# A change to a kernel

A Trainium2 kernel in raw Bass. Each change is traced through the code before it is run; then its result is given, and at the end why.

## The inputs

From the reference program:

~~~python
D_MODEL = 2048
BATCH = 1
SEQ = 256
DEPTH = 1
DEC_BATCH = 8
DEC_SEQ = 1
PAST_LEN = 2048
PAGE_SIZE = 128
MIX_WIDTH = D_MODEL
GLA_WIDTH = MIX_WIDTH // 2
RWKV_WIDTH = MIX_WIDTH - GLA_WIDTH
GLA_HEADS = 4
GLA_DV = GLA_WIDTH // GLA_HEADS
GLA_DK = GLA_DV // 2
GLA_KEY_WIDTH = GLA_HEADS * GLA_DK
GLA_GATE_RANK = 16
GLA_GATE_NORMALIZER = 16.0
GLA_CHUNK = 64
RWKV_HEAD = 64
RWKV_HEADS = RWKV_WIDTH // RWKV_HEAD
RWKV_W_RANK = 64
RWKV_A_RANK = 64
RWKV_G_RANK = 128
GLA_SPLITS = (GLA_KEY_WIDTH, GLA_KEY_WIDTH, GLA_WIDTH, GLA_GATE_RANK, GLA_WIDTH)
RWKV_SPLITS = (RWKV_WIDTH, RWKV_W_RANK, RWKV_WIDTH, RWKV_WIDTH, RWKV_A_RANK, RWKV_G_RANK)
GLA_COLS = sum(GLA_SPLITS)
RWKV_COLS = sum(RWKV_SPLITS)
IN_COLS = GLA_COLS + RWKV_COLS
N_GROUPS = 4
EXPERTS_PER_GROUP = 8
TOP_K_IN_GROUP = 2
EXPERT_FF = 512
NORM_EPS = 1e-6
GLA_NORM_EPS = 1e-5
RWKV_GN_EPS = 64e-5
kernel_name = 'hymba_gla_rwkv7_hmoe_adaln'
~~~

The reference program's inputs, by name, type and shape:

~~~text
x_prompt: float32 [1, 256, 2048]
x_sample: float32 [8, 1, 2048]
state_gla: float32 [1, 8, 4, 128, 256]
state_rwkv: float32 [1, 8, 16, 64, 64]
state_shift: float32 [1, 8, 3328]
c_prompt: float32 [1, 2048]
c_sample: float32 [8, 2048]
w_ada: float32 [1, 2048, 12288]
b_ada: float32 [1, 12288]
norm_mix: float32 [1, 2048]
norm_ffn: float32 [1, 2048]
w_in: float32 [1, 2048, 6416]
gla_gate_w2: float32 [1, 16, 512]
gla_gate_b: float32 [1, 512]
gla_norm: float32 [1, 256]
rwkv_mu: float32 [1, 3328]
rwkv_w0: float32 [1, 1024]
rwkv_w2: float32 [1, 64, 1024]
rwkv_a0: float32 [1, 1024]
rwkv_a2: float32 [1, 64, 1024]
rwkv_g2: float32 [1, 128, 1024]
rwkv_k_k: float32 [1, 1024]
rwkv_k_a: float32 [1, 1024]
rwkv_r_k: float32 [1, 16, 64]
rwkv_gn_w: float32 [1, 1024]
rwkv_gn_b: float32 [1, 1024]
w_out: float32 [1, 2048, 2048]
w_router_group: float32 [1, 2048, 4]
w_router_expert: float32 [1, 2048, 32]
w_exp_gate: float32 [1, 4, 8, 2048, 512]
w_exp_up: float32 [1, 4, 8, 2048, 512]
w_exp_down: float32 [1, 4, 8, 512, 2048]
norm_final: float32 [2048]
w_ada_final: float32 [2048, 4096]
b_ada_final: float32 [4096]
~~~

## The kernel

This version passes the check below. Parts that the changes do not touch are left out, as marked.

~~~python
from contextlib import ExitStack
import numpy as np
import concourse.bass as bass
from concourse import mybir
F32 = mybir.dt.float32
F32R = mybir.dt.float32r
I32 = mybir.dt.int32
ALU = mybir.AluOpType
ACT = mybir.ActivationFunctionType
AX = mybir.AxisListType
P = 128
D = 2048
KD = D // P
NP_ = 256
NS = 8
NT = NP_ + NS
TC = NP_ // P
COND = 1 + NS
CPAD = 32
BANK = 512
GLA_H, GLA_DK, GLA_DV = 4, 128, 256
GATE_RANK = 16
RH, RD = 16, 64
NPAIR = RH // 2
CH = 64
NCH = NP_ // CH
RCOLS = 3328
GCOLS = 3088
NG, NE, FF = 4, 8, 512
NEXP = NG * NE
# ... lines 31 to 33 left out
RING = 4096
MIX_SLOTS, MOE_SLOTS = 4, 6
STEPS = 6
NPAIRS = NEXP // 2
EPS, GLA_EPS, GN_EPS = 1e-6, 1e-5, 64e-5
HALF_E = float(np.exp(-0.5))
TQ, TK, TV, TOG, TR, TK7, TV7, TWA, TG7, TGL, NTILE = 0, 4, 8, 16, 24, 32, 40, 48, 49, 50, 51
# ... lines 41 to 43 left out
V_W0, V_A0, V_KK, V_KA, V_RK, V_GW, V_GBI, V_END = 208, 216, 224, 232, 240, 248, 256, 264
M_SH1, M_SC1, M_GT1, M_SH2, M_SC2, M_GT2, M_SHF, M_SCF = range(8)
def hymba_layer(nc, x_prompt, x_sample, state_gla, state_rwkv, state_shift, c_prompt, c_sample,
# ... lines 47 to 52 left out
    with ctx:
        sems = {}
        def S(name):
            if name not in sems:
                sems[name] = ctx.enter_context(nc.semaphore(name))
            return sems[name]
        ONCE = {
            "pe_step": (
                "cT_ps vec_ps shs_ps gl_ps gz_ps vs_ps kd_ps ks_ps gst_ps os_ps gn_ps kn_ps sv_ps sh_rows_ps shx_ps shw_ps "
                "sr_ps ys_ps lg_ps lgt_ps hsx_ps rk_ps rs_ps_end rss_ps "),
            "act_step": (
                "c_silu gl_hi g_ln eg kd_e vs_evac kd_evac ks_evac gst_evac gates_act "
                "gos_evac gla_sq kk_sq gla_root kn_root rate sv_w gla_moved sv_rest sv_evac sh_rows_ev sr_evac ms_root "
                "lg_evac rt_e1 rt_e2 sq_s rs_root rss_root "),
            "dve_step": (
                "c_zeroed cT_ready vecs_ready h_low gl_lo shs_ready x_kept gl_ready g_z g_log kd kk_raw gla_ms "
                "gla_inv gla_done kn_inv cw ka kk_done ck_zero shx_ready shw_ready x_back y_all ms_ready rs_mid "
                "rt_d1 rt_d2 routed cap_ready shs_in_ready x2_s u_s sqs_ready sqs_wide rs_sum rss_sum rs_tok rss_tok "),
        }
        def once(name):
            for sem, steps in ONCE.items():
                if name in steps.split():
                    return S(sem), steps.split().index(name) + 1
            raise KeyError(name)
        def sb(name, cols, rows=P, dt=F32):
            return ctx.enter_context(nc.sbuf_tensor(name, [rows, cols], dt))
        sizes = (("ring", (MOE_SLOTS - 1) * RING + KD * NT), ("ht", KD * NT), ("g2", 1024), ("pj", NTILE * NT))
        with ExitStack() as parts:
            ring_r, ht_r, g2_r, pj_r = (parts.enter_context(nc.sbuf_tensor(f"{name}_parts", [P, cols], F32R))
                                  for name, cols in sizes)
        ring, ht_flat, g2, pj_flat = (sb(name, cols) for name, cols in sizes)
        ta = ring[:, MIX_SLOTS * RING:MOE_SLOTS * RING]
        tb = ring[:, 2 * RING:MIX_SLOTS * RING]
        xt_flat = sb("xt", KD * NT)
        xt = xt_flat[:].rearrange("p (k n) -> p k n", n=NT)
        ht = ht_flat[:].rearrange("p (k n) -> p k n", n=NT)
        pj = pj_flat[:].rearrange("p (k n) -> p k n", n=NT)
        mod = sb("mod", 8 * KD * COND)[:].rearrange("p (s k n) -> p s k n", s=8, n=COND)
        vecs = sb("vecs", V_END)
        ident = sb("ident", P)
        ones = sb("ones", P)
        bones = sb("bones", P)
# ... lines 95 to 111 left out
        pb = [ctx.enter_context(nc.psum_tensor(f"pb{i}", [P, BANK], F32)) for i in range(8)]
# ... lines 113 to 115 left out
        w_hi = ring_r[:, MIX_SLOTS * RING:(MIX_SLOTS + 1) * RING].rearrange("p (m k c) -> p m k c", m=2, c=P)
# ... lines 117 to 153 left out
        ra, bonus, rb = (tiles8(pj_flat[:, i * W8:(i + 1) * W8]) for i in range(3))
# ... lines 155 to 159 left out
        sv_row = ht_flat[0:48, 2112:3136]
        wc = misc[:, 768:800].rearrange("p (t c) -> p t c", c=NCH)
        y8 = ht[:, 8:16, :]
        W_RT = [(k, pj_flat[:, (TWA if k < 7 else TGL) * NT + k % 7 * 36:(TWA if k < 7 else TGL) * NT + (k % 7 + 1) * 36])
                for k in range(14)] + [(k, rstd[:, (k - 14) * 36:(k - 13) * 36]) for k in (14, 15)]
        w_rt = [at for _, at in W_RT]
# ... lines 166 to 172 stand in the diff
        st, v_t, b_t, k_t = (s3[:, i * 512:(i + 1) * 512].rearrange("p (j n) -> p j n", n=CH) for i in range(4))
# ... lines 174 to 180 left out
        sr_new = pm
        SI = 8
        rs = [tb[:, 6400 + i * 512:6912 + i * 512].rearrange("p (i j) -> p i j", j=RD) for i in range(2)]
        rt = tb[:, 7424:7936].rearrange("p (i j) -> p i j", j=RD)
        sa_row, y_row = misc[:, 800:808], misc[:, 864:928]
        at = [0]
# ... lines 187 to 201 left out
        sg = room(FF)
        sg_in_rows = sg.rearrange("p (r c) -> p c r", c=FF // P)
        hid_t = room(FF).rearrange("p (c s) -> p c s", s=P)
# ... lines 205 to 213 left out
        pwt = g2_r[:, 0:NT]
# ... lines 215 to 218 left out
        eight = misc[:, 384:392]
# ... lines 220 to 234 left out
        def weight_tile(mem, s, m):
            return mem[:, s * RING:(s + 1) * RING].rearrange("p (k c) -> p k c", c=256)[:, :, m * P:(m + 1) * P]
# ... lines 237 to 241 left out
        IN_TILES = 50
        GLA_TILES = 24
        IN_DEST = [*range(24), TWA, TG7, *range(TK7, TK7 + 8), *range(TR, TR + 8), *range(TV7, TV7 + 8)]
# ... lines 245 to 258 left out
        def out_slot(i):
            return OUT_SLOTS[i % 4]
# ... lines 261 to 275 left out
        GATHER_BANKS = (7, 0, 1, 7)
# ... lines 277 to 281 left out
        EARLY = 2 * KD
# ... lines 283 to 291 stand in the diff
        END_ACT = (1, 3, 5)
        def y_end(b):
            if b < 8:
                cols = slice((b // 2) * BANK, (b // 2 + 1) * BANK)
# ... lines 296 to 304 left out
        def _(sp):
            def ada_load(sec):
                src = ada_src(sec)
# ... lines 308 to 351 left out
            def ada_load2(weights, sec, at, peeled=0, pieces=range(PIECES)):
                for i in pieces:
# ... lines 354 to 359 left out
                    src = weights[:, bass.ds(at * D, D)].rearrange("(k p) c -> p k c", p=P)
# ... lines 361 to 364 left out
            for tile, part, col, width in SHIFT_PARTS:
                at = tile * P + part
# ... lines 367 to 390 left out
            def expert_load(pair, step, freed=None):
                for q in range(2):
# ... lines 393 to 400 left out
                    src = w[0].rearrange("g e a b -> (g e) a b")[bass.ds(pair * 2 + q, 1)]
                    if step < 4:
                        src = src.rearrange("o (p k) f -> p (o k) f", p=P)[:, 8 * half:8 * half + 8, :]
                    else:
                        src = src.rearrange("o (p k) f -> p (o k) f", p=P)[:, 2 * half:2 * half + 2, :]
# ... lines 406 to 433 left out
        def _(pool):
# ... lines 435 to 452 left out
            for tile, part, col, width in SHIFT_PARTS:
                at = tile * P + part
# ... lines 455 to 497 left out
            pool.tensor_copy(gla_to.rearrange("p (h d) -> p h d", d=P),
                             ident[0:GLA_H, 0:GLA_H].unsqueeze(2).to_broadcast([GLA_H, GLA_H, P])).then_inc(S("consts"), 1)
            pool.wait_ge(S("state_out"), 16)
            pool.wait_ge(S("ki_ps"), 8)
            pool.dma_start(g2[:], rwkv_g2[0]).then_inc(S("late_in"), 16)
            pool.wait_ge(S("rs_evac"), 16)
            for first, last in ((0, 7), (7, 14), (14, 16)):
                at = (pj_flat[:, TWA * NT:TWA * NT + 252], pj_flat[:, TGL * NT:TGL * NT + 252], rstd[:, 0:72])[first // 7]
                at = at.rearrange("p (k c) -> p k c", c=NG + NEXP)
                rows = slice(first * P, last * P)
                pool.dma_start(at[:, :, 0:NG], w_router_group[0, rows].rearrange("(k p) c -> p k c", p=P))\
                    .then_inc(S("rt_in"), 16)
# ... lines 510 to 521 stand in the diff
            def over_j(x):
                return x.unsqueeze(2).to_broadcast([P, SI, RD])
            state_in = state_rwkv[0].rearrange("b h i j -> (b h) i j")
            state_out = sr_sample[0].rearrange("b h i j -> (b h) i j")
# ... lines 526 to 532 left out
            for n in range(RD // SI):
# ... lines 534 to 547 left out
                pool.dma_start(state_out[:, rows, :], s_).then_inc(S("rs_out"), 16)
                rs_link(pool.tensor_tensor(rt, s_, over_i(vr), ALU.mult))
                sum_keys(rt)
                pool.tensor_copy(y_row[:, rows].unsqueeze(2), rt[:, :, 0:1]).then_inc(S("ys_row"), 1)
                pool.wait_ge(S("ys_row"), n + 1)
                if n + 2 < RD // SI:
                    pool.wait_ge(S("rs_out"), (n + 1) * 16)
                    pool.dma_start(s_, state_in[:, (n + 2) * SI:(n + 3) * SI, :]).then_inc(S(f"rs_in{n % 2}"), 16)
            pool.wait_ge(S("ck_v"), 3 * NCH)
            pool.wait_ge(S("bonus_ev"), NCH + 1)
            pool.dma_start(x_again, x_prompt[0].rearrange("(c p) d -> p c d", p=P)).then_inc(S("late_in"), 16)
            pool.wait_ge(S("rs_out"), 16 * RD // SI)
            pool.wait_ge(*once("sr_evac"))
            for h in range(2):
# ... lines 562 to 574 stand in the diff
                            allow_small_or_imprecise_dtypes=True))
            rlink(pool.memset(slot_no[:, :, 0:NS], -4096.0))
            rlink(pool.iota(eight, pattern=[[1, NE]], base=0, channel_multiplier=0, allow_small_or_imprecise_dtypes=True))
            rlink(pool.memset(own_slot, 0.0))
            rlink(pool.tensor_copy(own_slot.rearrange("p (a s) -> p a s", a=2)[:, :, 0:NS], ident[0:NS, 0:NS].unsqueeze(1).to_broadcast([NS, 2, NS])))
            for k in range(KD):
# ... lines 581 to 583 left out
                if k == 0:
                    pool.wait_ge(S("ck_y"), 2 * NCH)
# ... lines 586 to 600 left out
        def _(act):
# ... lines 602 to 612 left out
            for g, group in enumerate(rows):
                at = 0
# ... lines 615 to 628 left out
            def square(sem, out, in_):
                act.activation(out, in_, ACT.Square).then_inc(S(sem), 1)
            def root(n):
# ... lines 632 to 660 left out
                act.copy(w_hi[:, t % 2], weight_tile(ring, in_slot(t), t % 2)).then_inc(S("w_hi"), 1)
            def evac(t):
                act.wait_ge(S("in_ps"), t + 1)
                src, d = pb[t % 2][:, 0:NT], IN_DEST[t]
# ... lines 665 to 789 left out
            def rate_out(first, n):
                for i in range(first, first + n):
                    t = i % 8
                    act.wait_ge(S("rs_ps"), i + 1)
                    dst, at = ((t0, V_W0), (rb, V_A0))[i // 8]
# ... lines 795 to 848 left out
            act.copy(ht[:, 0:8, :], o_gla).then_inc(once("gla_moved")[0], 1)
            act.wait_ge(S("ev_a"), GLA_TILES // 2 + 26)
            for b in range(7):
                act.wait_ge(S("so_ps"), b + 1)
                n = min(BANK, RCOLS - b * BANK)
                act.copy(shift_out[:, b * BANK:b * BANK + n], pb[b % 2][0:COND, 0:n]).then_inc(S("so_evac"), 1)
# ... lines 855 to 859 left out
            for b in range(2):
                last = act.copy(sv_row[:, b * BANK:(b + 1) * BANK], pb[b][0:48, :])
            last.then_inc(once("sv_evac")[0], 1)
            act.wait_ge(S("ss_out"), 16 * 2 * len(SHIFT_PARTS))
            def out_hi(ks):
# ... lines 865 to 880 stand in the diff
                        js = slice(4 * hf, 4 * hf + 4)
                        act.wait_ge(S("iv_p"), c * 10 + (2 * l - 1 + hf))
                        act.copy(pm[:, js, :], eight(P_BANKS[hf])[:, 0:4, :]).then_inc(S("iv_pe"), 1)
                def turned_out(i, dst, bank):
                    act.wait_ge(S("ck_v"), c * 3 + (i + 1))
                    act.copy(dst, eight(bank)).then_inc(S("ck_ve"), 1)
# ... lines 887 to 894 left out
                if c == 0:
                    act.wait_ge(*once("sh_rows_ps"))
                    act.copy(sh_turned, pb[6][:]).then_inc(once("sh_rows_ev")[0], 1)
                act.wait_ge(S("ck_u"), c + 1)
# ... lines 899 to 938 stand in the diff
                    act.wait_ge(S("sq_acc"), k - 1)
                    act.wait_ge(S("h2t_ps"), k - 1)
                act.activation(sq_mid[k % 2], xt[:, k, :], ACT.Square).then_inc(S("sq_mid"), 1)
# ... lines 942 to 991 left out
            def moe_act(ps):
# ... lines 993 to 999 left out
                if isinstance(ps, int):
                    act.wait_ge(*once("cap_ready"))
                    counts["act"] = act.value_load(most[0:1, 0:1], min_val=0, max_val=NP_)
                with act.Fori(0, NPAIRS) as i:
# ... lines 1004 to 1015 stand in the diff
                        else:
                            act.wait_ge(S("m_step"), t * STEPS + 6)
                        act.copy(y_hi[:, n * BANK:(n + 1) * BANK], pb[2 + n][:]).then_inc(S("m_yh"), 1)
# ... lines 1019 to 1024 left out
            for k in range(KD):
                act.wait_ge(S("m_done"), k + 1)
                act.activation(sq_end[:, k, 0:NP_], xt[:, k, 0:NP_], ACT.Square).then_inc(S("sq_end"), 1)
# ... lines 1028 to 1030 left out
            act.activation(sq_end[:, :, NP_:NT], xt[:, :, NP_:NT], ACT.Square).then_inc(once("sq_s")[0], 1)
# ... lines 1032 to 1043 left out
        def _(dve):
# ... lines 1045 to 1064 left out
            def vec(at, n, m):
                return vecs[:, at:at + n].unsqueeze(2).to_broadcast([P, n, m])
# ... lines 1067 to 1082 left out
            def ada(sec):
                n = sec
                dve.wait_ge(S("ada_tr"), n + 1)
                src = pb[6][:].rearrange("p (j g r) -> p g j r", j=4, g=4)[:, :, :, 0:COND]
# ... lines 1087 to 1116 left out
            def evac(t):
                src, d = pb[t % 2], IN_DEST[t]
# ... lines 1119 to 1185 left out
            def level_select(l):
                dve.wait_ge(S("lv_ps"), l + 1)
                src = [pb[2 + 2 * (l % 2) + i][:].rearrange("p (h n) -> p h n", n=P) for i in range(2)]
# ... lines 1189 to 1364 left out
            L = lt[:, :, 0, :]
# ... lines 1366 to 1401 stand in the diff
                    both = mboth.unsqueeze(1).to_broadcast([P, 4, 2, CH])
                    dve.tensor_tensor(dst[:, 4 * hf:4 * hf + 4], pb[bank][:].rearrange("p (j a n) -> p j a n", a=2, n=CH),
                                      both, ALU.mult).then_inc(S("ck_m"), 1)
                def level_of(l):
                    dve.tensor_tensor(lo[l % 2], L, over(cmask[:, l, :], 8), ALU.mult).then_inc(S("iv_lo"), 1)
# ... lines 1407 to 1421 left out
                if c == 1:
                    dve.tensor_copy(xt[:, :, NP_:NT], x_kept).then_inc(once("x_back")[0], 1)
# ... lines 1424 to 1428 left out
                for l in range(1, 6):
                    if l == 3:
# ... lines 1431 to 1436 stand in the diff
                        dve.tensor_copy(shw_e, pb[6][0:NG + NEXP, 256:256 + COND]).then_inc(once("shx_ready")[0], 1)
                        dve.wait_ge(*once("shw_ps"))
                        dve.tensor_copy(shw[:, 0, :], pb[6][:, 0:36])
# ... lines 1440 to 1447 stand in the diff
                        else:
# ... lines 1449 to 1457 left out
                if c == 0:
                    dve.wait_ge(S("ada_mod"), 5)
# ... lines 1460 to 1466 stand in the diff
                    dve.wait_ge(S("ck_y"), n + 1)
                    dve.tensor_tensor(st[:, js, :], st[:, js, :], pb[T_BANKS[hf]][:, 0:256].rearrange("p (j n) -> p j n", n=CH),
                                      ALU.add).then_inc(S("ck_sadd"), 1)
# ... lines 1470 to 1491 stand in the diff
                dve.tensor_tensor(ht_lo[:, ks, :], ht[:, ks, :], ht_hi[:, ks, :].bitcast(F32), ALU.subtract)\
# ... lines 1493 to 1497 left out
            for c in range(TC):
# ... lines 1499 to 1505 stand in the diff
            for t in range(KD):
# ... lines 1507 to 1513 left out
                dve.tensor_tensor(xt[:, t, NP_:NT], xt[:, t, NP_:NT], tmp_s, ALU.add).then_inc(S("x1"), 1)
# ... lines 1515 to 1596 left out
            def moe_dve(ps):
                if not isinstance(ps, int):
                    dve.tensor_scalar(sl, sl, -float(CAP), None, ALU.add)
                    dve.memset(own_w, 0.0).then_inc(S("m_next"), 1)
                    dve.wait_ge(S("m_next"), ps)
                    dve.wait_ge(S("m_ga"), ps * GA)
# ... lines 1603 to 1608 left out
                moe_gather_out(ps * GA, 1)
                if isinstance(ps, int):
                    counts["dve"] = dve.value_load(most[0:1, 0:1], min_val=0, max_val=NP_)
                with dve.Fori(0, NPAIRS) as i:
# ... lines 1613 to 1629 stand in the diff
                        cols = slice(n * BANK, (n + 1) * BANK)
# ... lines 1631 to 1637 left out
            for k in range(KD):
# ... lines 1639 to 1641 left out
                dve.scalar_tensor_tensor(out=xt[:, k, 0:NP_], in0=out[:, 0:NP_], scalar=mod[:, M_GT2, k, 0:1],
                                         in1=xt[:, k, 0:NP_], op0=ALU.mult, op1=ALU.add).then_inc(S("m_done"), 1)
# ... lines 1644 to 1683 left out
        def _(pe):
# ... lines 1685 to 1729 left out
            def x_turn(q):
                for k in range(4 * q, 4 * q + 4):
                    if k >= 4:
                        pe.wait_ge(S("xT_evac"), k - 3)
                    bank = pb[2 + k % 4]
# ... lines 1735 to 2040 left out
            for t in range(8):
                last = pe.transpose(pb[t // 4][0:48, (t % 4) * P:(t % 4 + 1) * P],
                                    sv[:, t].rearrange("p v b -> p (v b)"), ident[:])
            last.then_inc(once("sv_ps")[0], 1)
# ... lines 2045 to 2059 stand in the diff
                for j in range(4):
                    for g in range(4):
                        last = pe.matmul(pb[6][g * CPAD:g * CPAD + COND, j * P:(j + 1) * P], mod[:, M_SH2, 4 * g + j, :], ident[:],
# ... lines 2063 to 2093 left out
            for c in range(NCH):
# ... lines 2095 to 2120 left out
                def turned(i, src, bank):
                    for j in ALL:
                        for r in HEADS:
# ... lines 2124 to 2129 stand in the diff
                for hf in range(2):
                    for x, bank in zip((rb, rk), G_BANKS[hf]):
# ... lines 2132 to 2152 left out
                if c == 0:
                    pe.wait_ge(S("bonus_ev"), 1)
                    whole(6, t2, GROUPS[NCH]).then_inc(S("bonus_ps"), 1)
# ... lines 2156 to 2161 left out
                for j in ALL:
                    o = [pb[3][r, j * CH:(j + 1) * CH] for r in HEADS]
                    for h, r in enumerate(HEADS):
                        pe.matmul(o[h], ra[r, j, now], st[r, j, :], start=True, stop=False)
                    for h, r in enumerate(HEADS):
                        last = pe.matmul(o[h], mk[r, j, 0, :], v_t[r, j, :], start=False, stop=True)
                last.then_inc(S("ck_u"), 1)
# ... lines 2169 to 2183 stand in the diff
                if c == 0:
                    shift_logits()
# ... lines 2186 to 2192 stand in the diff
                    ada_piece(c + 5, 1)
                for hf in range(2):
# ... lines 2195 to 2204 stand in the diff
                for hf in range(2):
# ... lines 2206 to 2218 left out
                            last = pe.matmul(o, v_t[r, j, :], mk[r, j, 1, :], start=False, stop=True)
# ... lines 2220 to 2238 stand in the diff
                for c in range(TC):
                    last = pe.transpose(pb[X_BANKS[k % 2]][:, c * P:(c + 1) * P], x_again[:, c, k * P:(k + 1) * P], ident[:])
# ... lines 2241 to 2263 stand in the diff
                return pe.matmul(pb[6][0:NG + NEXP, 0:NT], w_rt[k], u_mid[k % 2], start=(k == 0), stop=(k == KD - 1))
            def mid_turn(k):
# ... lines 2266 to 2269 left out
                pe.transpose(pb[7][0:NS, NP_:NP_ + P], u_mid[k % 2][:, NP_:NT], ident[:]).then_inc(S("h2t_ps"), 1)
# ... lines 2271 to 2334 left out
            def moe_gather(b):
                bank = pb[GATHER_BANKS[b]]
# ... lines 2337 to 2350 left out
            def moe_step(t, step):
# ... lines 2352 to 2361 left out
                else:
                    w = [slot(moe_slot(step, q)).rearrange("p (k f) -> p k f", f=D) for q in range(2)]
                    for n in range(4):
                        for j in range(2):
                            c = (step - 4) * 2 + j
                            for q in range(2):
                                last = pe.matmul(pb[2 + n][SLOT * q:SLOT * q + SLOT, :], hid_t[:, c, SLOT * q:SLOT * q + SLOT],
                                                 w[q][:, j, n * BANK:(n + 1) * BANK], start=(c == 0), stop=(c == 3))
                        if step == 5 and n < 3:
                            last.then_inc(S("m_yb"), 1)
                last.then_inc(S("m_step"), 1)
# ... lines 2373 to 2379 stand in the diff
                    pe.wait_ge(S("h_norm"), TC)
# ... lines 2381 to 2387 left out
                with pe.Fori(0, NPAIRS) as i:
# ... lines 2389 to 2403 left out
                        pe.matmul(pb[6][:, 0:2], disp[:, c, :], comb[:, c, bass.ds(i * 2, 2)], start=(c == 0), stop=False)
# ... lines 2405 to 2421 stand in the diff
            moe_pe(0)
            count = counts["pe"]
            with pe.If(count > CAP):
                with pe.Fori(1, PASSES) as ps:
                    moe_pe(ps)
                pe.wait_ge(S("m_yl"), PASSES * NPAIRS * 4 + 4)
            def last_scatter(k):
                pe.wait_ge(S("m_yl"), NPAIRS * 4 + k // 4 + 1)
# ... lines 2430 to 2433 left out
                pe.matmul(out, y_hi[:, k * P:(k + 1) * P], pwt, start=False, stop=True).then_inc(S("m_last"), 1)
# ... lines 2435 to 2490 left out
def kernel(**inputs):
# ... lines 2492 to 2495 left out
    for name, value in inputs.items():
        a = np.ascontiguousarray(value)
        arrays[f"in_{name}"] = a
        args[name] = nc.dram_tensor(f"in_{name}", a.shape, mybir.dt.from_np(a.dtype), kind="ExternalInput").ap()
    for name, shape in _OUTS:
        args[name] = nc.dram_tensor(f"out_{name}", shape, F32, kind="ExternalOutput").ap()
    args["scratch"] = nc.dram_tensor("vector_scratch", (48, 1024), F32, kind="Internal").ap()
# ... lines 2503 to 2505 left out
~~~

## The check

Each version is built for the chip and then run in the instruction-level simulator with its race detector on. The run must end, and the outputs must be finite and agree with the reference within bounds. A version can fail by a data race, a semaphore race, a deadlock, NaN or inf, wrong values, a read of memory that it has not written, or a refusal by the build. The simulator fills memory that was never written with NaN and refuses most reads of bytes that still belong to an earlier tile. The race detector takes semaphore waits and drains, with what follows from them, as order. Queue order serves between TensorE's matmuls and transposes, except in the row-tile case below; on another engine it does not order a compute instruction's write after an earlier compute instruction's read, whatever the distance. It also counts as data races, when nothing orders them, two engines on one PSUM bank and 32-partition quadrant, reads included; two matmuls from different row tiles of one tiling mode into one bank and quadrant; and two Pool instructions in which different Q7 cores both read or both write the same 16 partitions, the cores being counted from each operand's start partition. A wait on an engine's compute instruction covers its earlier compute instructions. Most reads of SBUF or PSUM bytes last written under another tensor's name are refused, padding included.

## Change 1, to the kernel above

~~~diff
--- before.py
+++ after.py
@@ -166,7 +166,8 @@
         shx = rstd[:, 72:72 + KD * COND].rearrange("p (k n) -> p k n", n=COND)
         shw = misc[:, 928:1000].rearrange("p (a e) -> p a e", a=2)
         shw_e = misc[0:NG + NEXP, 1000:1000 + COND]
-        sh_turned = xt_flat[:, 0:BANK]
+        sh_turned = ring[:, MIX_SLOTS * RING + 7744:MIX_SLOTS * RING + 7744 + BANK]
+        gates, gates_s = xt[:, 0:8, 0:NP_], g2[:, 512:576].rearrange("p (t n) -> p t n", n=NS)
         lt, mk = (ta[:, i * 1024:(i + 1) * 1024].rearrange("p (j a n) -> p j a n", a=2, n=CH) for i in range(2))
         ttm = ta[:, 2048:3072].rearrange("p (f a j n) -> p f a j n", f=2, a=2, n=CH)
         lo = [ta[:, 3072 + i * 512:3584 + i * 512].rearrange("p (j n) -> p j n", n=CH) for i in range(2)]
@@ -283,9 +284,20 @@
         EARLY_AT = (TR * NT, TV7 * NT, TK7 * NT)
         EARLY_PER_TILE = (0, 1, 2, 1, 2, 1, 2, 1, 2, 2, 2, 1, 2, 2, 1, 2, 2, 1, 2, 2, 1)
         GROUPS = [slice(c * CH, (c + 1) * CH) for c in range(NCH)] + [slice(NP_, NT)]
-        def gn_step(n, i):
-            last = NCH - 1
-            return 3 * n + i + 1 if n < last else 3 * last + 2 * i + n - last + 1
+        LAST, SAMPLES = NCH - 1, NCH
+        GN_PS = [(n, i) for n in (0, 1, 2, SAMPLES, LAST) for i in ("sum", "squares")]
+        GN_ACT = [(n, i) for n in (0, 1, 2, SAMPLES, LAST) for i in ("square", "root")]
+        GN_DVE = [(n, i) for n in (0, 1) for i in ("centre", "variance", "finish")]
+        GN_DVE += [(2, "centre"), (2, "variance"), (SAMPLES, "centre"), (2, "finish"), (SAMPLES, "variance"),
+                   (LAST, "centre"), (LAST, "variance"), (SAMPLES, "finish"), (LAST, "finish")]
+        def gn_ps(n, what):
+            return S("gn_ps"), GN_PS.index((n, what)) + 1
+        def gn_act(n, what):
+            return S("gn_act"), GN_ACT.index((n, what)) + 1
+        def gn_dve(n, what):
+            return S("gn_dve"), GN_DVE.index((n, what)) + 1
+        def w_hi_out(t, part):
+            return IN_TILES + (2 * part + t + 1 if t < 2 else t + 3)
         SUM_BANKS = (7, 5)
         END_BANKS = (4, 6, 3, 0, 1, 2)
         END_DVE = (0, 2, 4, 6, 7, 8)
@@ -510,12 +522,12 @@
                 pool.dma_start(at[:, :, NG:NG + NEXP], w_router_expert[0, rows].rearrange("(k p) c -> p k c", p=P))\
                     .then_inc(S("rt_in"), 16)
             pool.wait_ge(*once("sv_evac"))
-            pool.dma_start(scratch, sv_row).then_inc(S("sv_store"), 16)
-            pool.wait_ge(S("sv_store"), 16)
+            pool.dma_start(scratch, sv_row).then_inc(S("sv_moved"), 16)
+            pool.wait_ge(S("sv_moved"), 16)
             for v in range(6):
                 pool.dma_start(svt[:, v, :], scratch[v * NS:(v + 1) * NS, :].rearrange("b (h d) -> (b h) d", d=RD))\
-                    .then_inc(S("sv_in"), 16)
-            pool.wait_ge(S("sv_in"), 96)
+                    .then_inc(S("sv_moved"), 16)
+            pool.wait_ge(S("sv_moved"), 112)
             vr, vw, vk, vv, vkk, vb = (svt[:, i, :] for i in range(6))
             def over_i(x):
                 return x.unsqueeze(1).to_broadcast([P, SI, RD])
@@ -562,13 +574,14 @@
                 r = slice(RD * h, RD * h + RD)
                 pool.dma_start(sr_prompt[0, 0].rearrange("(p h) i j -> h i p j", h=2)[h], sr_new[r, :, :])\
                     .then_inc(S("state_out"), 16)
-            def out_weight_lo(t):
-                pool.wait_ge(S("w_hi"), IN_TILES + t + 1)
-                s, m = out_slot(t // 2), t % 2
-                pool.tensor_tensor(weight_tile(ring_r, s, m), weight_tile(ring, s, m), w_hi[:, m].bitcast(F32),
+            def out_weight_lo(t, part):
+                pool.wait_ge(S("w_hi"), w_hi_out(t, part))
+                s, m, ks = out_slot(t // 2), t % 2, slice(8 * part, 8 * part + 8)
+                pool.tensor_tensor(weight_tile(ring_r, s, m)[:, ks], weight_tile(ring, s, m)[:, ks], w_hi[:, m, ks].bitcast(F32),
                                    ALU.subtract).then_inc(S("w_lo"), 1)
-            out_weight_lo(0)
-            out_weight_lo(1)
+            for part in range(2):
+                for t in range(2):
+                    out_weight_lo(t, part)
             assert rs_link.n == N_CONSTS + N_MASKS + 1 + N_STATE
             rlink = Chain(pool, "consts", rs_link.n)
             rlink(pool.iota(slot_no, pattern=[[0, 2], [1, SLOT]], base=0, channel_multiplier=0,
@@ -865,16 +878,19 @@
                 act.copy(ht_hi[:, ks, :], ht[:, ks, :]).then_inc(S("o_hi"), 1)
             def gn_square(n):
                 g = GROUPS[n]
-                act.wait_ge(S("gn_dve"), gn_step(n, 0))
+                act.wait_ge(*gn_dve(n, "centre"))
                 act.activation(ra[:, :, g], y8[:, :, g], ACT.Square).then_inc(S("gn_act"), 1)
             def gn_sqrt(n):
                 g = GROUPS[n]
-                act.wait_ge(S("gn_dve"), gn_step(n, 1))
+                act.wait_ge(*gn_dve(n, "variance"))
                 act.activation(rb[:, :, g], rb[:, :, g], ACT.Sqrt).then_inc(S("gn_act"), 1)
-            act.wait_ge(S("sv_store"), 16)
+            act.wait_ge(S("sv_moved"), 16)
             def eight(bank):
                 return pb[bank][:].rearrange("p (j n) -> p j n", n=CH)
             P_BANKS = (0, 2)
+            def gates_out(i):
+                act.wait_ge(S("gate_ps"), i + 1)
+                act.copy(gates[:, 2 * i:2 * i + 2, :], pb[5][:].rearrange("p (t n) -> p t n", n=NP_)).then_inc(S("gate_ev"), 1)
             for c in range(NCH):
                 def inverse_out(l):
                     for hf in range(2):
@@ -899,40 +915,54 @@
                 act.copy(um, eight(3)).then_inc(S("ck_ue"), 1)
                 if c > 0:
                     gn_square(c - 1)
+                else:
+                    gates_out(0)
+                    gates_out(1)
                 inverse_out(4)
+                if c == 0:
+                    gates_out(2)
                 ada(c + 4)
                 if c > 0:
                     gn_sqrt(c - 1)
+                else:
+                    gates_out(3)
                 inverse_out(5)
+                if c == 0:
+                    act.wait_ge(S("gate_ps"), 5)
+                    act.copy(gates_s, pb[5][:, 0:8 * NS].rearrange("p (t n) -> p t n", n=NS)).then_inc(S("gate_ev"), 1)
+                if c == NCH - 1:
+                    gn_square(SAMPLES)
                 for hf in range(2):
                     act.wait_ge(S("ck_sa"), c * 2 + (hf + 1))
                     act.copy(sa[:, 4 * hf:4 * hf + 4, :], eight(P_BANKS[hf])[:, 0:4, :]).then_inc(S("ck_sae"), 1)
                 act.wait_ge(S("ck_y"), c * 2 + 2)
                 act.copy(y8[:, :, c * CH:(c + 1) * CH], eight(3)).then_inc(S("ck_yev"), 1)
-            act.wait_ge(*once("sr_ps"))
-            act.copy(sr_new, eight(0)).then_inc(once("sr_evac")[0], 1)
-            def out_weight_hi(t):
+            def out_weight_hi(t, ks=slice(0, KD)):
                 s, m = out_slot(t // 2), t % 2
                 act.wait_ge(S(f"ring_full{s}"), out_loads(t // 2))
                 if t >= 2:
                     act.wait_ge(S("out_ps"), t - 1)
-                act.copy(w_hi[:, m], weight_tile(ring, s, m)).then_inc(S("w_hi"), 1)
+                act.copy(w_hi[:, m, ks], weight_tile(ring, s, m)[:, ks]).then_inc(S("w_hi"), 1)
             def x_out(k):
                 act.wait_ge(S("xT_ps"), KD + k + 1)
                 act.copy(xt[:, k, 0:NP_], pb[X_BANKS[k % 2]][:, 0:NP_]).then_inc(S("xT_evac"), 1)
             act.wait_ge(S("ck_y"), 2 * NCH)
-            out_weight_hi(0)
-            gn_square(NCH - 1)
-            out_weight_hi(1)
-            gn_sqrt(NCH - 1)
-            gn_square(NCH)
-            gn_sqrt(NCH)
+            low, high = slice(0, 8), slice(8, KD)
+            out_weight_hi(0, low)
+            gn_sqrt(SAMPLES)
+            act.wait_ge(*once("sr_ps"))
+            act.copy(sr_new, eight(0)).then_inc(once("sr_evac")[0], 1)
+            gn_square(LAST)
+            out_weight_hi(1, low)
+            gn_sqrt(LAST)
+            out_weight_hi(0, high)
+            out_weight_hi(1, high)
+            for i in range(2):
+                act.wait_ge(*gn_dve(LAST, "finish"))
+                act.wait_ge(S("state_out"), 48)
+                out_hi(slice(8 + 4 * i, 12 + 4 * i))
             x_out(0)
             x_out(1)
-            for i in range(2):
-                act.wait_ge(S("gn_dve"), gn_step(NCH, 2))
-                act.wait_ge(S("state_out"), 48)
-                out_hi(slice(8 + 4 * i, 12 + 4 * i))
             def mid_parts(k):
                 act.wait_ge(S("x1"), k + 1)
                 if k >= 2:
@@ -1004,12 +1034,12 @@
                     t = ps * NPAIRS + i
                     moe_gather_out(ps * GA + i * 4, 2)
                     act.wait_ge(S("m_step"), t * STEPS + 2)
-                    act.activation(sg, pb[0][:], ACT.Silu).then_inc(S("m_sg"), 1)
-                    act.wait_ge(S("m_wt"), t + 1)
-                    act.copy(pwt[:, 0:NP_], pb[7][:, 0:NP_]).then_inc(S("m_wte"), 1)
+                    act.activation(sg, pb[0][:], ACT.Silu).then_inc(S("m_act"), 1)
+                    act.wait_ge(S("m_turn"), t * 2 + 1)
+                    act.copy(pwt[:, 0:NP_], pb[7][:, 0:NP_]).then_inc(S("m_act"), 1)
                     moe_gather_out(ps * GA + i * 4 + 4, 0)
-                    act.wait_ge(S("m_hp"), t + 1)
-                    act.copy(hid_t, pb[6][:].rearrange("p (c s) -> p c s", s=P)).then_inc(S("m_ht"), 1)
+                    act.wait_ge(S("m_turn"), t * 2 + 2)
+                    act.copy(hid_t, pb[6][:].rearrange("p (c s) -> p c s", s=P)).then_inc(S("m_act"), 1)
                     for n in range(4):
                         if n < 3:
                             act.wait_ge(S("m_yb"), t * 3 + n + 1)
@@ -1366,36 +1396,44 @@
             T_BANKS = (1, 4)
             def pairs(x):
                 return x.rearrange("p (f j) n -> p f j n", f=2)
-            def sums(bank, g):
+            def sums(bank, g, at=0):
                 n = g.stop - g.start
-                return pb[bank][:, 0:8 * n].rearrange("p (t n) -> p t n", n=n)
+                return pb[bank][:, at:at + 8 * n].rearrange("p (t n) -> p t n", n=n)
             def bonus_out(n):
                 g = GROUPS[n]
                 dve.wait_ge(S("bonus_ps"), (1 if n == 0 else 2 if n == NCH else n + 2))
                 dve.tensor_tensor(bonus[:, :, g], sums(6, g), rv[:, :, g], ALU.mult).then_inc(S("bonus_ev"), 1)
-            def gn_centre(n, bank):
+            def gate_of(n):
+                return gates[:, :, GROUPS[n]] if n < NCH else gates_s
+            def wide8(at, n):
                 g = GROUPS[n]
-                dve.wait_ge(S("gn_ps"), gn_step(n, 0))
-                dve.scalar_tensor_tensor(out=y8[:, :, g], in0=sums(bank, g), scalar=-1.0 / RD, in1=y8[:, :, g],
+                return vec(at, 8, g.stop - g.start)
+            def bonus_gated(n):
+                g = GROUPS[n]
+                dve.wait_ge(S("gate_ev"), 5)
+                link(dve.tensor_tensor(bonus[:, :, g], bonus[:, :, g], wide8(V_GBI, n), ALU.add))
+                dve.tensor_tensor(bonus[:, :, g], bonus[:, :, g], gate_of(n), ALU.mult).then_inc(S("bonus_dve"), 1)
+            def gn_centre(n, bank, at=0):
+                g = GROUPS[n]
+                dve.wait_ge(*gn_ps(n, "sum"))
+                dve.scalar_tensor_tensor(out=y8[:, :, g], in0=sums(bank, g, at), scalar=-1.0 / RD, in1=y8[:, :, g],
                                          op0=ALU.mult, op1=ALU.add).then_inc(S("gn_dve"), 1)
-            def gn_variance(n, bank):
+            def gn_scale(n):
                 g = GROUPS[n]
-                dve.wait_ge(S("gn_ps"), gn_step(n, 1))
-                dve.tensor_scalar(rb[:, :, g], sums(bank, g), 1.0 / RD, GN_EPS, ALU.mult, ALU.add).then_inc(S("gn_dve"), 1)
-            def gn_finish(n, bank):
+                dve.wait_ge(*gn_act(n, "square"))
+                link(dve.tensor_tensor(y8[:, :, g], y8[:, :, g], wide8(V_GW, n), ALU.mult))
+                link(dve.tensor_tensor(y8[:, :, g], y8[:, :, g], gate_of(n), ALU.mult))
+            def gn_variance(n, bank, at=0):
                 g = GROUPS[n]
-                dve.wait_ge(S("gn_act"), 2 * n + 2)
+                dve.wait_ge(*gn_ps(n, "squares"))
+                dve.tensor_scalar(rb[:, :, g], sums(bank, g, at), 1.0 / RD, GN_EPS, ALU.mult, ALU.add).then_inc(S("gn_dve"), 1)
+            def gn_finish(n):
+                g = GROUPS[n]
+                dve.wait_ge(*gn_act(n, "root"))
                 link(dve.reciprocal(rb[:, :, g], rb[:, :, g]))
-                for t in range(8):
-                    last = dve.scalar_tensor_tensor(out=y8[:, t, g], in0=y8[:, t, g], scalar=vecs[:, V_GW + t:V_GW + t + 1],
-                                                    in1=rb[:, t, g], op0=ALU.mult, op1=ALU.mult)
-                link(last)
-                for t in range(8):
-                    last = dve.scalar_tensor_tensor(out=y8[:, t, g], in0=y8[:, t, g], scalar=vecs[:, V_GBI + t:V_GBI + t + 1],
-                                                    in1=bonus[:, t, g], op0=ALU.add, op1=ALU.add)
-                link(last)
-                dve.wait_ge(S("gn_ps"), gn_step(n, 2))
-                dve.tensor_tensor(y8[:, :, g], y8[:, :, g], sums(bank, g), ALU.mult).then_inc(S("gn_dve"), 1)
+                link(dve.tensor_tensor(y8[:, :, g], y8[:, :, g], rb[:, :, g], ALU.mult))
+                dve.wait_ge(S("bonus_dve"), (0, 1, NCH).index(n) + 1 if n in (0, 1, NCH) else n + 2)
+                dve.tensor_tensor(y8[:, :, g], y8[:, :, g], bonus[:, :, g], ALU.add).then_inc(S("gn_dve"), 1)
             for c in range(NCH):
                 def masked(hf, dst, bank, count):
                     dve.wait_ge(S("ck_g"), c * 3 + (hf + 1))
@@ -1431,6 +1469,13 @@
                         bonus_out(c)
                         if c == 0:
                             bonus_out(NCH)
+                        if c == 1:
+                            dve.wait_ge(S("bonus_ev"), 3)
+                            for n in (0, 1, NCH):
+                                bonus_gated(n)
+                        elif c > 1:
+                            dve.wait_ge(S("bonus_ev"), c + 2)
+                            bonus_gated(c)
                     if l == 5 and c == 0:
                         dve.wait_ge(*once("shx_ps"))
                         dve.tensor_copy(shx, pb[6][:, 0:KD * COND].rearrange("p (k n) -> p k n", n=COND))
@@ -1440,8 +1485,18 @@
                         dve.tensor_copy(shw[0:NS, 1, :], pb[6][0:NS, 36:72]).then_inc(once("shw_ready")[0], 1)
                     if l == 4 and c > 0:
                         gn_centre(c - 1, 6)
+                        gn_scale(c - 1)
+                        if c == NCH - 1:
+                            dve.wait_ge(*once("ys_ps"))
+                            for h in range(2):
+                                last = dve.tensor_copy(y8[RD * h:RD * h + RD, :, NP_:NT],
+                                                       pb[5][0:RD, 0:P].rearrange("p (b t h) -> p h t b", b=NS, h=2)[:, h])
+                            last.then_inc(once("y_all")[0], 1)
+                            dve.wait_ge(*once("y_all"))
                     if l == 5 and c > 0:
                         gn_variance(c - 1, 6)
+                        if c == NCH - 1:
+                            gn_centre(SAMPLES, 5, P)
                     if l < 5:
                         if l > 1:
                             dve.wait_ge(S("iv_p"), c * 10 + (2 * l - 2))
@@ -1460,7 +1515,9 @@
                     dve.scalar_tensor_tensor(out=gscale[:, :, :], in0=mod[:, M_SC2], scalar=1.0, in1=vec(V_NFFN, KD, COND),
                                              op0=ALU.add, op1=ALU.mult).then_inc(S("mod_g"), 1)
                 if c > 0:
-                    gn_finish(c - 1, 6)
+                    gn_finish(c - 1)
+                if c == NCH - 1:
+                    gn_variance(SAMPLES, 5, P + 8 * NS)
                 for hf in range(2):
                     n = c * 2 + hf
                     js = slice(4 * hf, 4 * hf + 4)
@@ -1470,22 +1527,14 @@
                     dve.wait_ge(S("ck_sadd"), n + 1)
                     dve.tensor_tensor(st[:, js, :], st[:, js, :],
                                       wc[:, js, c:c + 1].to_broadcast([P, 4, CH]), ALU.mult).then_inc(S("ck_s"), 1)
-            dve.wait_ge(*once("ys_ps"))
-            dve.wait_ge(S("ck_yev"), NCH)
-            for h in range(2):
-                last = dve.tensor_copy(y8[RD * h:RD * h + RD, :, NP_:NT],
-                                       pb[5][0:RD, 0:P].rearrange("p (b t h) -> p h t b", b=NS, h=2)[:, h])
-            last.then_inc(once("y_all")[0], 1)
-            dve.wait_ge(*once("y_all"))
-            L, SAMPLES = NCH - 1, NCH
-            gn_centre(L, 6)
-            gn_centre(SAMPLES, 2)
+            gn_centre(LAST, 6)
             dve.memset(misc[:, 520:532], 1.0)
             dve.memset(acc_s, 0.0)
-            gn_variance(L, 3)
-            gn_variance(SAMPLES, 2)
-            gn_finish(L, 6)
-            gn_finish(SAMPLES, 2)
+            gn_scale(LAST)
+            gn_variance(LAST, 3)
+            gn_scale(SAMPLES)
+            gn_finish(SAMPLES)
+            gn_finish(LAST)
             for i in range(2):
                 ks = slice(8 + 4 * i, 12 + 4 * i)
                 dve.wait_ge(S("o_hi"), i + 2)
@@ -1499,7 +1548,7 @@
                 dve.tensor_scalar(pwt[:, c * P:(c + 1) * P], ident[:], 0.0, None, ALU.mult)
             link(dve.tensor_tensor(pwt[:, NP_:NT], ident[:, 0:NS], ident[:, SLOT:SLOT + NS], ALU.add))
             def out_weight_lo(t):
-                dve.wait_ge(S("w_hi"), IN_TILES + t + 1)
+                dve.wait_ge(S("w_hi"), w_hi_out(t, 0))
                 s, m = out_slot(t // 2), t % 2
                 dve.tensor_tensor(weight_tile(ring_r, s, m), weight_tile(ring, s, m), w_hi[:, m].bitcast(F32),
                                   ALU.subtract).then_inc(S("w_lo_d"), 1)
@@ -1613,17 +1662,17 @@
                     t = ps * NPAIRS + i
                     moe_gather_out(ps * GA + i * 4, 3)
                     moe_add(t)
-                    dve.wait_ge(S("m_wt"), t + 1)
+                    dve.wait_ge(S("m_turn"), t * 2 + 1)
                     for q in range(2):
                         r = slice(SLOT * q, SLOT * q + SLOT)
                         last = dve.tensor_copy(w_slot[r, :], pb[6][r, q:q + 1])
-                    last.then_inc(S("m_ws"), 1)
+                    last.then_inc(S("m_dve"), 1)
                     moe_dispatch(ps * 17 + i + 1, i + 1)
-                    dve.wait_ge(S("m_ws"), t + 1)
-                    dve.wait_ge(S("m_sg"), t + 1)
+                    dve.wait_ge(S("m_dve"), t * 2 + 1)
+                    dve.wait_ge(S("m_act"), t * 3 + 1)
                     dve.wait_ge(S("m_step"), t * STEPS + 4)
                     dve.scalar_tensor_tensor(out=sg, in0=sg, scalar=w_slot, in1=pb[1][:], op0=ALU.mult, op1=ALU.mult)\
-                        .then_inc(S("m_hid"), 1)
+                        .then_inc(S("m_dve"), 1)
                     moe_gather_out(ps * GA + i * 4 + 4, 1)
                     for n in range(4):
                         dve.wait_ge(S("m_yh"), t * 4 + n + 1)
@@ -2045,15 +2094,20 @@
             ada_piece(4, 3)
             pe.wait_ge(S("ki_evac"), 8)
             pe.wait_ge(*once("sv_evac"))
-            def whole(bank, src, g):
+            def whole(bank, src, g, at=0):
                 n = g.stop - g.start
-                return pe.matmul(pb[bank][:, 0:8 * n], bones[:], src[:, :, g], start=True, stop=True)
-            def gate(n, bank):
-                g = GROUPS[n]
-                w = g.stop - g.start
-                for t in range(8):
-                    last = pe.matmul(pb[bank][:, t * w:(t + 1) * w], g2[:, t * P:(t + 1) * P], pj[:, TG7, g], start=True, stop=True)
-                last.then_inc(S("gn_ps"), 1)
+                return pe.matmul(pb[bank][:, at:at + 8 * n], bones[:], src[:, :, g], start=True, stop=True)
+            def gate(i):
+                if i == 0:
+                    pe.wait_ge(S("late_in"), 16)
+                    pe.wait_ge(S("ck_ve"), 3)
+                else:
+                    pe.wait_ge(S("gate_ev"), i)
+                n, ts, g = (NP_, range(2 * i, 2 * i + 2), slice(0, NP_)) if i < 4 else (NS, range(8), GROUPS[SAMPLES])
+                for t in ts:
+                    at = (t - ts[0]) * n
+                    last = pe.matmul(pb[5][:, at:at + n], g2[:, t * P:(t + 1) * P], pj[:, TG7, g], start=True, stop=True)
+                last.then_inc(S("gate_ps"), 1)
             def shift_rows():
                 pe.wait_ge(S("bonus_ev"), 2)
                 pe.wait_ge(S("ada_mod"), 4)
@@ -2124,6 +2178,7 @@
                             last = pe.matmul(pb[bank][r, j * CH:(j + 1) * CH], src[r, j, now], ceye[r, :], start=True, stop=True)
                     last.then_inc(S("ck_v"), 1)
                 if c > 0:
+                    pe.wait_ge(S("gate_ev"), 5)
                     pe.wait_ge(S("ck_s"), c * 2)
                     pe.wait_ge(S("ck_yev"), c)
                 pe.wait_ge(S("ck_in"), 4)
@@ -2169,15 +2224,30 @@
                 if c > 0:
                     pe.wait_ge(S("bonus_ev"), c + 2)
                     whole(6, y8, GROUPS[c - 1]).then_inc(S("gn_ps"), 1)
+                else:
+                    gate(0)
+                if c == NCH - 1:
+                    pe.wait_ge(S("ck_ve"), c * 3 + 3)
+                    pe.wait_ge(S("ys_row"), RD // SI)
+                    pe.transpose(pb[5][0:RD, 0:P], y_row, ident[:]).then_inc(once("ys_ps")[0], 1)
                 inverse_grow(3)
+                if c == 0:
+                    gate(1)
                 ada_piece(c + 4, 7)
                 if c == 0:
                     shift_turned()
                 inverse_step(4)
                 if c > 0:
-                    pe.wait_ge(S("gn_act"), 2 * c - 1)
+                    pe.wait_ge(*gn_act(c - 1, "square"))
                     whole(6, ra, GROUPS[c - 1]).then_inc(S("gn_ps"), 1)
+                else:
+                    gate(2)
+                if c == NCH - 1:
+                    pe.wait_ge(*once("y_all"))
+                    whole(5, y8, GROUPS[SAMPLES], P).then_inc(S("gn_ps"), 1)
                 inverse_grow(4)
+                if c == 0:
+                    gate(3)
                 if c < 3:
                     ada_piece(c + 5, 0)
                 inverse_step(5)
@@ -2186,7 +2256,9 @@
                     pe.wait_ge(*once("shw_ready"))
                 pe.wait_ge(S("bonus_ev"), c + 2)
                 if c > 0:
-                    pe.wait_ge(S("gn_dve"), gn_step(c - 1, 1))
+                    pe.wait_ge(*gn_dve(c - 1, "variance"))
+                else:
+                    gate(4)
                 ada_turn(c + 4)
                 inverse_grow(5)
                 if c < 3:
@@ -2195,10 +2267,9 @@
                     pe.wait_ge(S("iv_tn"), c * 10 + (9 + hf))
                     pe.wait_ge(S("ck_ue"), c + 1)
                     each(P_BANKS[hf], ttm[:, hf, 0], of(um[:, 4 * hf:4 * hf + 4]), range(4)).then_inc(S("ck_sa"), 1)
-                if c > 0:
-                    pe.wait_ge(S("late_in"), 16)
-                    pe.wait_ge(S("ada_mod"), c + 5)
-                    gate(c - 1, 6)
+                if c == NCH - 1:
+                    pe.wait_ge(*gn_act(SAMPLES, "square"))
+                    whole(5, ra, GROUPS[SAMPLES], P + 8 * NS).then_inc(S("gn_ps"), 1)
                 if c < 3:
                     ada_piece(c + 5, 2)
                 pe.wait_ge(S("ck_ve"), c * 3 + 3)
@@ -2220,19 +2291,14 @@
                     last.then_inc(S("ck_y"), 1)
                 if c < 3:
                     ada_piece(c + 5, 3)
+            pe.wait_ge(S("ck_yev"), NCH)
+            pe.wait_ge(S("ada_mod"), 8)
+            whole(6, y8, GROUPS[LAST]).then_inc(S("gn_ps"), 1)
             pe.wait_ge(S("ck_s"), 2 * NCH)
-            pe.wait_ge(S("ck_yev"), NCH)
             for t in ALL:
                 for r in HEADS:
                     last = pe.matmul(pb[0][r, t * CH:(t + 1) * CH], st[r, t, :], ceye[r, :], start=True, stop=True)
             last.then_inc(once("sr_ps")[0], 1)
-            pe.wait_ge(S("ys_row"), RD // SI)
-            pe.transpose(pb[5][0:RD, 0:P], y_row, ident[:]).then_inc(once("ys_ps")[0], 1)
-            L, SAMPLES = NCH - 1, NCH
-            pe.wait_ge(S("gn_dve"), gn_step(NCH - 2, 2))
-            whole(6, y8, GROUPS[L]).then_inc(S("gn_ps"), 1)
-            pe.wait_ge(*once("y_all"))
-            whole(2, y8, GROUPS[SAMPLES]).then_inc(S("gn_ps"), 1)
             def x_turn_again(k):
                 if k >= 2:
                     pe.wait_ge(S("xT_evac"), KD + k - 1)
@@ -2241,23 +2307,20 @@
                 last.then_inc(S("xT_ps"), 1)
             pe.wait_ge(S("late_in"), 32)
             x_turn_again(0)
-            pe.wait_ge(S("gn_act"), 2 * NCH - 1)
-            whole(3, ra, GROUPS[L]).then_inc(S("gn_ps"), 1)
+            pe.wait_ge(*gn_dve(SAMPLES, "variance"))
             x_turn_again(1)
-            pe.wait_ge(S("gn_act"), 2 * NCH + 1)
-            whole(2, ra, GROUPS[SAMPLES]).then_inc(S("gn_ps"), 1)
-            gate(L, 6)
-            pe.wait_ge(S("gn_dve"), gn_step(NCH, 1))
-            gate(SAMPLES, 2)
+            pe.wait_ge(*gn_act(LAST, "square"))
+            whole(3, ra, GROUPS[LAST]).then_inc(S("gn_ps"), 1)
             def out_tile(t, first=0, end=KD):
                 return project(pb[t % 4][:, 0:NT], w_hi[:, t % 2], weight_tile(ring_r, out_slot(t // 2), t % 2), first, end)
             pe.wait_ge(S("out_lo"), 1)
             pe.wait_ge(*once("sr_evac"))
             pe.wait_ge(S("ada_mod"), 8)
             for t in range(2):
-                pe.wait_ge(S("w_lo"), IN_TILES + t + 1)
+                pe.wait_ge(S("w_lo"), w_hi_out(t, 0))
                 out_tile(t, 0, 8)
             pe.wait_ge(S("out_lo"), 3)
+            pe.wait_ge(S("w_lo"), w_hi_out(1, 1))
             def mid_logits(k):
                 pe.wait_ge(S("um_act"), k + 1)
                 pe.wait_ge(S("um_pool"), k + 1)
@@ -2373,7 +2436,7 @@
             def moe_pe(ps):
                 pe.wait_ge(S("m_dp"), ps * 17 + 1)
                 if not isinstance(ps, int):
-                    pe.wait_ge(S("m_hid"), ps * NPAIRS)
+                    pe.wait_ge(S("m_dve"), ps * (2 * NPAIRS))
                     pe.wait_ge(S("m_xga"), ps * XG)
                     pe.wait_ge(S("m_xgd"), ps * XG)
                 else:
@@ -2405,17 +2468,17 @@
                     pe.matmul(pb[6][:, 0:2], own_slot, comb[0:NS, TC, bass.ds(i * 2, 2)], start=False, stop=True)
                     for c in range(TC):
                         last = pe.transpose(pb[7][:, c * P:(c + 1) * P], disp[:, c, :], ident[:])
-                    last.then_inc(S("m_wt"), 1)
+                    last.then_inc(S("m_turn"), 1)
                     moe_step(t, 3)
-                    pe.wait_ge(S("m_wte"), t + 1)
+                    pe.wait_ge(S("m_act"), t * 3 + 2)
                     pe.wait_ge(S("m_dp"), n + 2)
                     moe_gather(0)
-                    pe.wait_ge(S("m_hid"), t + 1)
+                    pe.wait_ge(S("m_dve"), t * 2 + 2)
                     for c in range(4):
                         last = pe.transpose(pb[6][:, c * P:(c + 1) * P], sg_in_rows[:, c, :], ident[:])
-                    last.then_inc(S("m_hp"), 1)
+                    last.then_inc(S("m_turn"), 1)
                     moe_gather(1)
-                    pe.wait_ge(S("m_ht"), t + 1)
+                    pe.wait_ge(S("m_act"), t * 3 + 3)
                     pe.wait_ge(S("m_add"), t * KD + KD)
                     moe_step(t, 4)
                     moe_step(t, 5)
~~~

### Trace

1. The diff in order.
 - `sh_turned` moves from `xt_flat[:, 0:512]` to ring columns 24128..24640. New `gates` sits in `xt[:, 0:8, 0:256]`, and `gates_s` in `g2[:, 512:576]`.
 - `gn_step` gives way to the tables GN_PS, GN_ACT and GN_DVE; `w_hi_out` is new.
 - Pool: `sv_store` and `sv_in` merge into `sv_moved`, and the first two output weights are split in halves.
 - Act: `gates_out`, `gates_s`, sample square in chunk 3, weight halves, `x_out` moved after `out_hi`; MoE semaphores merge into `m_act`.
 - DVE: `bonus_gated`, `gn_scale`, shorter `gn_finish`, sample copy inside chunk 3; `m_dve`.
 - PE: `gate(0..4)` into pb[5] in chunk 0, sample transpose and sums in pb[5] in chunk 3, a new tail order; `m_turn`.

2. Space. Ring has 5*4096 + 16*264 = 24704 columns; `sh_turned` ends at 24640, so it is in bounds. Does another live buffer hold those bytes in chunk 0? The lines that place the rest of `ta` past 4096 are left out. The printed `lt`, `mk`, `ttm`, `lo` end at `ta` 4096 and `w_hi` at the same place, below 7744. No printed buffer collides.

3. `gates` in `xt`. The `x_back` copy writes only `xt[:, :, NP_:NT]`, columns 256..264, so it misses columns 0..256. The next writer is `x_out(0)`, on Act, now after `act.wait_ge(*gn_dve(LAST, "finish"))`; DVE's last gate read precedes that increment. Had `x_out` stayed ahead of `out_hi`, it would have raced with `gn_scale`; the move closes it. Earlier tenants of `xt` are in left-out lines.

4. `gates_s` overwrites weight columns that `gate(4)` reads at t = 4 (g2 columns 512..640). Act waits `gate_ps` >= 5 first, and that increment sits on gate(4)'s last matmul. Matmuls complete in program order by the Trainium skill's TensorE page, so all reads of g2 are over. `pwt` takes only g2 columns 0..264, after the finishes.

5. Is g2 loaded? Pool issues it before its `rs_evac` wait; `gate(0)` waits `late_in` >= 16. The second `late_in` DMA follows Pool's `ck_v` >= 12, which PE reaches after gate(0), so only the g2 load can meet the first wait.

6. Chunk 0 hand-over on pb[5]. PE: gate(0), grow 3, gate(1) after gate_ev 1, step 4, gate(2) after gate_ev 2, grow 4, gate(3) after 3, step 5, gate(4) after 4. Act: `gates_out(0)`, `(1)`, `inverse_out(4)`, `(2)`, ada(4), `(3)`, `inverse_out(5)`, `gates_s`. Could they lock? `inverse_out(4)` needs step 4, which follows gate(1); gate(1) needs only `gates_out(0)`. `gates_out(2)` needs gate(2), issued before grow 4. ada(4) follows piece 7, issued before step 4. `gates_s` needs gate(4), which needs `gates_out(3)`. No cycle. Each gate waits out the previous read, so pb[5] never has two engines at once; later chunks begin with `pe.wait_ge(S("gate_ev"), 5)`. Widths: two tiles of 256 fill 512 columns; the last is 8*8 = 64.

7. Before gate(0), pb[5] may hold a turned tile. `ck_ve` >= 3 covers it. That Act evacuates the third turned tile before `ck_u` is in left-out lines.

8. The tables against program order.
 - gn_ps: 0, 1, 2 in pairs, then PE's `whole(5, y8, SAMPLES)`, `whole(5, ra, SAMPLES)`, LAST sum, LAST squares: indices 7, 8, 9, 10. They match.
 - gn_act: square(2), sqrt(2), square(S) in chunk 3, then sqrt(S), square(L), sqrt(L). Matches.
 - gn_dve in chunk 3: centre 2, variance 2, centre S, finish 2, variance S; then centre L, variance L, finish S, finish L. Matches GN_DVE exactly.

9. `bonus_dve` counts: at c = 1 groups 0, 1, NCH give 1, 2, 3; c = 2 gives 4, c = 3 gives 5. `gn_finish` waits index+1 or n+2: 1, 2, 4, 5, and 3 for samples. Equal. `bonus_ev` at c = 1 reaches 3 (0, NCH, 1), as waited.

10. Arithmetic. Old: (y*gw*r + gbi + bonus)*gate. New: y*gw*gate*r + (bonus+gbi)*gate. The same. `gn_scale` changes y8 in place; does the square see the scaled value? It waits `gn_act` square first. PE's sum read ended before `gn_centre`.

11. Chunk 3 samples. PE waits `ys_row` 8; Pool's loop waits nothing from the chunks in its printed lines. DVE lost its `ck_yev` wait before writing sample columns of y8, whose bytes overlap `sv_row` (from column 2112 of ht). The `scratch` DMA read is ordered: Pool waits `sv_moved` before the loop that feeds `ys_row`, PE waits on that, DVE waits `ys_ps`. Act's y8 copies touch columns below 256. Then `y_all` separates DVE's pb[5] read from the sum at column 128; centre S, square S, then the sum at 192 are chained. The bank's `has_written` clearing is harmless, since every matmul there starts and stops alone.

12. Lock in chunk 3? PE waits `y_all` after step 4; DVE reaches it via `gn_scale(2)`, which needs Act's square(2), placed before `inverse_out(4)`. Act's square(S) needs centre S, needing PE's sum S. PE's second sample sum follows `ck_sa`. All advance.

13. pb[6] lost `gate(c-1, 6)` with its `ada_mod` wait. The next write comes after the `ck_s` >= 2c wait at the next chunk's top; those DVE increments follow that chunk's work, where `ada_mod` is waited on for c = 0 (the DVE ada call itself is left out). After chunk 3 PE waits `ada_mod` 8 explicitly. `x_turn_again(1)` gains a wait for variance S, protecting pb[5] if X_BANKS names it.

14. Weight halves. Act order (0,low), (1,low), (0,high), (1,high) gives w_hi 51..54; `w_hi_out` gives 51, 52, 53, 54, and t = 2 gives 55. Pool's w_lo follows the same order; PE waits 51, 52 for k 0..8 and 54 for the rest. The first w_hi write (ta 0..1024, over `lt`) now precedes `sr_ps`, but waits `ck_y` 8, after PE consumed the level products made from `lt`. Closed.

15. Merged semaphores. `sv_moved`: Act's 16 can only be the store, because Pool waits before the loads; 16 + 96 = 112. `m_act` is 3 per pair, PE waits 3t+2 and 3t+3; `m_turn` 2t+1, 2t+2; `m_dve` 2t+1, 2t+2, with each increment from one engine. `w_slot` rewriting follows m_turn 2t+1, which follows PE's wait for `m_dve` 2t. Left-out users of the old names cannot be seen.

16. Weighing: no printed line fails. The riskiest access is `gates_s` over live g2 weights, closed by `act.wait_ge(S("gate_ps"), 5)`. Remaining risk lies in unprinted tenants of `xt` and ring past 24128. The forecast is a pass.

Verdict before the run: it passes the check (chance of passing: 82 in 100).

### Result

The version deadlocked.

~~~text
DeadlockException: Deadlock detected!
simulate(): machine quiescent with 49 timeline(s) still parked — deadlock:
  core 0 I-1769: parked on SemWait { wait: SyncWait { sync_type: semaphore, id: 203, ant_name: Some("gn_dve"), wait_mode: sem_ge_imm, wait_value: Some(8), wait_reg: None }, receive_overhead_ns: 8 }
  core 0 I-283: parked on SemWait { wait: SyncWait { sync_type: semaphore, id: 116, ant_name: Some("out_ps"), wait_mode: sem_ge_imm, wait_value: Some(2), wait_reg: None }, receive_overhead_ns: 0 }
  core 0 I-3092: parked on SemWait { wait: SyncWait { sync_type: semaphore, id: 115, ant_name: Some("pe_step"), wait_mode: sem_ge_imm, wait_value: Some(18), wait_reg: None }, receive_overhead_ns: 7 }
[cut]
~~~

## Trying a fix

The message, cut after three waits, parks one on `pe_step` >= 18 and one on `gn_dve` >= 8. `once` returns the place of a name in the `ONCE` list: `sr_ps` is 17 and `ys_ps` is 18. The change moves PE's `ys_ps` increment into chunk 3, before that of `sr_ps`, so it raises `pe_step` only to 17. DVE waits for 18 ahead of `y_all` and `gn_variance(2)`. Value 7 is centre 2 and 8 is variance 2, on which Act's `gn_sqrt(2)` waits. PE needs `y_all` before it can reach the `sr_ps` increment, so the circle is closed. The list must follow the new order. Swapping its two names also stops `sr_ps` from being met by the `ys_ps` increment; moving the transpose back would undo the change. The order of `y_all` after `x_back` and of `sr_evac` still holds.

~~~diff
--- before.py
+++ after.py
@@ -60,5 +60,5 @@
             "pe_step": (
                 "cT_ps vec_ps shs_ps gl_ps gz_ps vs_ps kd_ps ks_ps gst_ps os_ps gn_ps kn_ps sv_ps sh_rows_ps shx_ps shw_ps "
-                "sr_ps ys_ps lg_ps lgt_ps hsx_ps rk_ps rs_ps_end rss_ps "),
+                "ys_ps sr_ps lg_ps lgt_ps hsx_ps rk_ps rs_ps_end rss_ps "),
             "act_step": (
                 "c_silu gl_hi g_ln eg kd_e vs_evac kd_evac ks_evac gst_evac gates_act "
~~~

With the names swapped, the transpose raises `pe_step` to 17 and DVE waits for 17. Act's wait before `sr_new` becomes 18, which only the state transposes supply. Later names keep their numbers and no space is added. The deadlock may have hidden a second fault in the new tail, in the weight halves or in left-out tenants of `xt` and the ring, but the printed counts and bank hand-overs there agree, so a pass is likelier. Chance of passing: 85 in 100.

The patched version passed the check.

The run confirms that swapping the two names removes the deadlock and that no second fault in the check lay behind it; the patched version was not run on a chip. The patch cures the fault at the list. It adds no wait and no order beyond what the names already meant, and gives up neither an overlap nor a part of the change. The printed lines show no other list entry to mend.

## Why change 1 failed

The rule comes from the code of `once`: a wait built from a name's place in `ONCE` stands for that name's increment only if that increment is the producing engine's increment of that number. Before the change PE incremented `sr_ps` and then `ys_ps`, both after the chunk loop and in the order listed, and that agreement protected both waits.

A chip would hang too: the Trainium skill's page on debugging hangs names an unsatisfiable set of semaphore waits as a cause.

The trace in hindsight. Step 12 went wrong. It asked "Lock in chunk 3?" and let DVE reach `y_all` through `gn_scale(2)`, without putting a number on the wait between them, `dve.wait_ge(*once("ys_ps"))`. Step 11 used that wait as an ordering link, again without its value.

Step 8 compared three tables with program order, but only the new ones. No step visited the older table, `ONCE`, although step 1 had recorded both the chunk 3 transpose and "a new tail order", which was the cue. Step 15 checked the merged semaphores and passed over this shared one. Step 16's "no printed line fails" is false for that reason.

Step 3 is also wrong that `x_out` would have raced with `gn_scale` had it stayed ahead of `out_hi`. Act's `gn_sqrt(LAST)` comes before that place and waits for `gn_variance(LAST, 3)`, which DVE issues after `gn_scale(LAST)`, the last reader of `gates`; `gn_scale(SAMPLES)` reads `gates_s`, which lies in g2.

The counts of `bonus_dve` in step 9, `w_hi_out` in step 14 and `m_act` in step 15 recount correctly. In the patched version the places of `ys_ps` and `sr_ps` in `ONCE` agree with PE's order as well.

To carry over. When a change moves an increment on a semaphore whose wait values come from a name's place in a list, recount the whole list against the producer's new program order, including lists that the diff does not touch.
